# A change to a kernel

A Trainium2 kernel in raw Bass for eight cores. Each change is traced through the code before it is run; then its result is given, and at the end why.

## The inputs

From the reference program:

~~~python
D_MODEL = 1024
BATCH = 1
SEQ = 512
DEPTH = 1
N_META = 16
D_RNN = D_MODEL
N_RNN_BLOCKS = 4
RNN_BLOCK = D_RNN // N_RNN_BLOCKS
CONV_WIDTH = 4
LRU_C = 8.0
POOL_WINDOWS = (2, 4, 8, 16)
N_POOL_GROUPS = len(POOL_WINDOWS)
D_POOL = D_MODEL // 2
POOL_GROUP = D_POOL // N_POOL_GROUPS
N_BRANCH = 2
D_IN_PROJ = 2 * D_RNN + D_POOL + N_BRANCH * D_MODEL
PEER_HEADS = 8
PEER_NKEYS = 128
N_EXPERTS = PEER_NKEYS * PEER_NKEYS
PEER_DK = 256
PEER_HALF = PEER_DK // 2
PEER_TOPK = 16
PEER_TOKENS_PER_STEP = 256
ALPHA = (2.0 * DEPTH) ** 0.25
BETA = (8.0 * DEPTH) ** -0.25
LN_EPS = 1e-5
kernel_name = "hybrid_rglru_pool_peer_deepnorm"
_drawn_inputs = setup_inputs
def setup_inputs(seed: int = 0) -> dict:
    key = jax.random.key(seed)
    ks = jax.random.split(key, 26)
    f32 = jnp.float32
    nrm = lambda k, shape, scale: jax.random.normal(k, shape, f32) * scale
    L = DEPTH
    u_a = jax.random.uniform(ks[11], (L, D_RNN), f32, minval=0.9, maxval=0.999)
    a_base = u_a ** (1.0 / LRU_C)
    return {
        "x": nrm(ks[0], (BATCH, SEQ, D_MODEL), 1.0),
        "meta": nrm(ks[1], (N_META, D_MODEL), 1.0),
        "ln_in_g": 1.0 + nrm(ks[2], (D_MODEL,), 0.02),
        "ln_in_b": nrm(ks[3], (D_MODEL,), 0.02),
        "w_in": nrm(ks[4], (L, D_MODEL, D_IN_PROJ), D_MODEL ** -0.5),
        "conv_w": nrm(ks[5], (L, CONV_WIDTH, D_RNN), CONV_WIDTH ** -0.5),
        "conv_b": nrm(ks[6], (L, D_RNN), 0.01),
        "w_rg": nrm(ks[7], (L, N_RNN_BLOCKS, RNN_BLOCK, RNN_BLOCK), RNN_BLOCK ** -0.5),
        "b_rg": nrm(ks[8], (L, N_RNN_BLOCKS, RNN_BLOCK), 0.01),
        "w_ig": nrm(ks[9], (L, N_RNN_BLOCKS, RNN_BLOCK, RNN_BLOCK), RNN_BLOCK ** -0.5),
        "b_ig": nrm(ks[10], (L, N_RNN_BLOCKS, RNN_BLOCK), 0.01),
        "lru_L": jnp.log(a_base) - jnp.log1p(-a_base),
        "w_proj_a": nrm(ks[12], (L, D_RNN, D_MODEL), D_RNN ** -0.5),
        "pool_w": nrm(ks[13], (L, N_POOL_GROUPS, POOL_GROUP, POOL_GROUP), POOL_GROUP ** -0.5),
        "pool_scale": 1.0 + nrm(ks[14], (L, D_POOL), 0.02),
        "w_proj_b": nrm(ks[15], (L, D_POOL, D_MODEL), D_POOL ** -0.5),
        "w_out": nrm(ks[16], (L, D_MODEL, D_MODEL), BETA * D_MODEL ** -0.5),
        "ln1_g": 1.0 + nrm(ks[17], (L, D_MODEL), 0.02),
        "ln1_b": nrm(ks[18], (L, D_MODEL), 0.02),
        "w_q": nrm(ks[19], (L, D_MODEL, PEER_HEADS * PEER_DK), D_MODEL ** -0.5),
        "sub_keys": nrm(ks[20], (L, PEER_HEADS, 2, PEER_NKEYS, PEER_HALF), PEER_HALF ** -0.5),
        "expert_u": nrm(ks[21], (L, N_EXPERTS, D_MODEL), D_MODEL ** -0.5),
        "expert_v": nrm(ks[22], (L, N_EXPERTS, D_MODEL), BETA),
        "ln2_g": 1.0 + nrm(ks[23], (L, D_MODEL), 0.02),
        "ln2_b": nrm(ks[24], (L, D_MODEL), 0.02),
    }
def setup_inputs(seed=0):
    import zlib
    import numpy as np
    out = dict(_drawn_inputs(seed))
    spreads = {}
    factors = {'b_rg': 46.517, 'b_ig': 35.107, 'pool_scale': 3.332, 'ln2_g': 8.487, 'ln2_b': 8.286}
    for name, (base, spread) in spreads.items():
        noise = np.random.default_rng([zlib.crc32(name.encode()), seed]).standard_normal(out[name].shape)
        drawn = base * np.exp(spread * noise) if base else spread * noise
        out[name] = __import__('jax').numpy.asarray(drawn.astype(out[name].dtype))
    for name, factor in factors.items():
        out[name] = (out[name] * factor).astype(out[name].dtype)
    return out
~~~

## The kernel

This version passes the check below. Parts that the changes do not touch are left out, as marked.

~~~python
from contextlib import ExitStack
# ... lines 2 to 8 stand in the diff
AX_X = mybir.AxisListType.X
CORES = 8
P = 128
D = 1024
HD = D // 2
META = 16
N = 512
OWN = N // CORES
SEQ = META + N
C = D // P
# ... lines 19 to 21 left out
PW = OWN + 16
HEADS = 8
KEYS = 128
# ... lines 25 to 28 left out
EPS = 1e-5
LRU_C = 8.0
NEG = -3.0e38
# ... lines 32 to 51 stand in the diff
    return [(kind, k) for kind, ends in (("gla", GLA_FILL), ("glb", GLB_FILL))
            for k in range(ends[fill - 1] if fill else 0, ends[fill])]
STREAM = ([("gr", 0), ("gr", 1), ("rnn", 0), ("gr", 2), ("rnn", 1)] + [("gr", k) for k in range(3, C)]
          + logits(0) + logits(1) + [("rnn", m) for m in range(2, 5)] + [("xp", k) for k in range(C // 2)] + logits(2)
          + [("rnn", m) for m in range(5, 8)] + logits(3) + [("rnn", m) for m in range(8, 11)] + logits(4)
          + [("rnn", 11)]
          + [("yb", k) for k in range(POOL_GROUPS)] + [("ya", k) for k in range(C)]
          + [(f"q{n}", k) for n in range(len(PIECES)) for k in range(len(PIECES[n]) * C // 2)])
# ... lines 60 to 66 stand in the diff
class Steps:
    def __init__(self, eng, sem):
        self.eng, self.sem, self.n = eng, sem, 0
    def done(self, ins):
        ins.then_inc(self.sem, 1)
        self.n += 1
    def wait(self):
        self.eng.wait_ge(self.sem, self.n)
def layer(nc, xs_d, ln_d, par_d, ident_d, pair_d, sel_d, iota_d, poolw_d, wgr_d, wgl_d, wxp_d, wrnn_d,
# ... lines 76 to 82 left out
    def place(name, shape, dt, cursor=top):
        t = nc.alloc_sbuf_tensor_at(name, shape, dt, offset=cursor[0])
        cursor[0] += size(shape)
        assert cursor[0] <= nc.sbuf_usable_end, (name, cursor[0] - nc.sbuf_usable_end)
        return t
    ring = place("ring", [P, RING, D], F32)
# ... lines 89 to 96 left out
    stats = place("stats", [P, NT, 12], F32)
    mv = place("mv", [P, NT, 2], F32)
    veps = place("veps", [P, NT], F32)
    sdev = place("sdev", [P, NT], F32)
    rstd = place("rstd", [P, NT], F32)
# ... lines 102 to 108 stand in the diff
    yat = place("yat", [P, C, OWN], F32)
    tha = place("tha", [P, HD], F32)
    thb = place("thb", [P, HD], F32)
    xp = thb
    poolw = place("poolw", [P, POOL_GROUPS, P], F32)
    poolt = place("poolt", [P, POOL_GROUPS, OWN], F32)
# ... lines 115 to 153 stand in the diff
    h1t = place("h1t", [P, HD], F32, r)
    q = place("q", [P, D], F32, r)
    qt = place("qt", [P, D], F32, r)
    final = place("final", [P, HD], F32, r)
# ... lines 158 to 172 left out
    ce = place("ce", [P, ROUNDS, TOPK], F32, r)
    wsum = place("wsum", [P, ROUNDS, 2], F32, r)
    wts = place("wts", [P, SLOTS], F32, r)
# ... lines 176 to 182 stand in the diff
    with ExitStack() as ctx:
        ps = ctx.enter_context(nc.psum_tensor("ps", [P, 8, 512], F32))
        def sem(name):
            return ctx.enter_context(nc.semaphore(name))
        ring_in = [sem(f"ring_in{s}") for s in range(RING)]
        x_in = [sem(f"x_in{k}") for k in range(NT)]
        lnh_in, keys_in, wo_in, ident_in, par_in, const_in, pool_in = (
            sem(s) for s in ("lnh_in", "keys_in", "wo_in", "ident_in", "par_in", "const_in", "pool_in"))
# ... lines 191 to 212 stand in the diff
        h1t_done, h1t_act, h1t_dve, q_done, q_ready, qt_done, qt_ready, s_ready = (
            sem(s) for s in ("h1t_done", "h1t_act", "h1t_dve", "q_done", "q_ready", "qt_done", "qt_ready", "s_ready"))
        idx_ready, ce_ready, cexp_done = sem("idx_ready"), sem("ce_ready"), sem("cexp_done")
        uv_in = [sem(f"uv_in{s}") for s in range(BUFS)]
        last_v_in = sem("last_v_in")
        z_ready, gz_ready, diag_ready, v_used = (
            sem(s) for s in ("z_ready", "gz_ready", "diag_ready", "v_used"))
        out_ready, out_stored = sem("out_ready"), sem("out_stored")
        X_BANK, RI_BANK = (0, 1), (2, 3, 4)
        TR_BANK = ((6, 7), (2, 3), (4, 5), (2, 3), (4, 5))
        GR_BANK, GELT_BANK, GLA_BANK, GLB_BANK = 7, (7, 5), 6, 7
        XP_BANK, POOLT_BANK, MIXT_BANK, YB_BANK, YA_BANK, O_BANK = 5, 5, 5, 5, 4, 3
        MGT_BANK, PST_BANK, H1T_BANK = (0, 1), (1, 2), (2, 0)
        Q_BANK, QT_BANK, S_BANK, F_BANK = (3, 0, 2), (4, 1, 3), (5, 6, 4), 7
        QUARTERS = HD // 2
        def ring_slot(name):
            return POS[name] % RING
        def ring_full(name):
            return ring_in[ring_slot(name)], 16 * (POS[name] // RING + 1)
        def multiplied(kind):
            return used, max(CONSUMED[name] for name in STREAM if name[0] == kind)
        def rnn_multiplied(m):
            kind, k = RNN[m]
            return (x_done, X_AT[(k, 1)] + 1) if kind == "x" else (ri_done, 8 * k + 8)
        block = ctx.enter_context(nc.Block())
        @block.sync
        def _(sp):
            def source(name):
                kind, k = name
                rows = slice(k * P, (k + 1) * P)
                if kind == "rnn":
# ... lines 244 to 246 left out
                if kind[0] == "q":
                    return wq_d[k + sum(len(rounds) * C // 2 for rounds in PIECES[:int(kind[1])])]
                if kind in ("gla", "glb"):
                    return wgl_d["gla glb".split().index(kind), rows]
                return {"gr": wgr_d, "ya": wpa_d, "yb": wpb_d}[kind][rows]
            def stream(names):
                for name in names:
# ... lines 254 to 260 stand in the diff
                sp.dma_start(tile_rows(k), xs_d[row:row + rows, :]).then_inc(x_in[k], 16)
            for k in range(3):
                rows_in(k)
            stream(STREAM[:6])
            rows_in(3)
            stream(STREAM[6:7])
            rows_in(4)
            stream(STREAM[7:POS[("xp", 0)]])
            sp.dma_start(poolw[:, :, :], poolw_d).then_inc(pool_in, 16)
            for constant, source_d in ((pair, pair_d), (sel2, sel_d), (iota, iota_d)):
                sp.dma_start(constant[:, :], source_d).then_inc(const_in, 16)
            stream(STREAM[POS[("xp", 0)]:])
            sp.wait_ge(out_ready, 2)
            sp.dma_start(out_d.rearrange("t (h d) -> h t d", h=2), final[:, :]).then_inc(out_stored, 16)
            sp.wait_ge(out_stored, 16)
# ... lines 276 to 301 stand in the diff
                for half in range(2):
                    G.dma_start(h1dup[copy * OWN:(copy + 1) * OWN, half * HD:(half + 1) * HD],
                                h1[half * OWN:(half + 1) * OWN, :]).then_inc(h1dup_in, 16)
            for j in range(SLOTS):
# ... lines 306 to 311 left out
                if j < SLOTS - 1:
                    G.indirect_dma_start(uv[:, j % BUFS, :], None, uv_d,
                                         bass.IndirectOffsetOnAxis(ap=idx[:, j:j + 1], axis=0))\
                        .then_inc(uv_in[j % BUFS], 16)
                else:
                    rows = uv_d.rearrange("e (h d) -> (e h) d", h=2)
                    for half, arrived in enumerate((uv_in[j % BUFS], last_v_in)):
                        G.indirect_dma_start(uv[:, j % BUFS, half * D:(half + 1) * D], None, rows,
                                             bass.IndirectOffsetOnAxis(ap=last_idx[:, half:half + 1], axis=0))\
                            .then_inc(arrived, 16)
# ... lines 322 to 331 stand in the diff
                              tile[:, half * HD:(half + 1) * HD], start=start, stop=stop)
                return last
            def own_product(kind, ks, bank, stationary, total):
                for k in ks:
                    pe.wait_ge(*ring_full((kind, k)))
                    halves(bank, stationary(k), ring[:, ring_slot((kind, k)), :], k == 0, k == total - 1)\
                        .then_inc(used, 1)
            def own_rows(k):
                return ht32[:, k, PW - OWN:PW]
# ... lines 341 to 343 left out
            def row_transposes(t):
                pe.wait_ge(h_ready, t + 1)
                if t >= 3:
                    pe.wait_ge(rows_act, t - 1)
                    pe.wait_ge(rows_dve, t - 1)
                rows = TILES[t][1]
                per = C // len(TR_BANK[t])
                for b, bank in enumerate(TR_BANK[t]):
                    for k in range(per):
                        c = b * per + k
                        w = 512 // per
                        last = nc.tensor.transpose(ps[:, bank, k * w:k * w + rows],
                                                   tile_rows(t)[:, c * P:(c + 1) * P], ident[0:rows, 0:rows])
                    last.then_inc(tr_done, 1)
            def square_transposes(banks, src, done, at=0, squares=HD // P, per_bank=2, ready=None, first=None):
                for b in range(0, squares, per_bank):
                    if ready is not None:
                        pe.wait_ge(ready, b // per_bank + 1)
                    for j in range(b, min(b + per_bank, squares)):
                        out = ps[:, banks[j // per_bank], j % per_bank * P:(j % per_bank + 1) * P]
                        cols = slice(at + j * P, at + (j + 1) * P)
                        if first is None:
                            last = nc.tensor.transpose(out, src[:, cols], ident[:, :])
                        else:
                            mm(out, first[:, cols], ident[:, :], start=True, stop=False)
                            last = mm(out, src[:, cols], ident[:, :], start=False, stop=True)
                    last.then_inc(done, 1)
            def keep_warm(times, bank):
                for _ in range(times):
# ... lines 373 to 397 stand in the diff
                        if u >= len(RI_BANK):
                            pe.wait_ge(ri_evac, u - len(RI_BANK) + 1)
# ... lines 400 to 409 stand in the diff
            row_transposes(OWN_TILE)
            row_transposes(1)
            pe.wait_ge(rows_act, OWN_TILE + 1)
            pe.wait_ge(rows_dve, OWN_TILE + 1)
# ... lines 414 to 420 stand in the diff
            row_transposes(3)
            x_unit(1, 0)
# ... lines 423 to 429 stand in the diff
            square_transposes(GELT_BANK, gr, gelt_done)
            logits_of(1)
            x_chunk(2)
# ... lines 433 to 435 left out
            for k in range(C):
                name = ("xp", k // 2)
                if k % 2 == 0:
                    pe.wait_ge(*ring_full(name))
                for g in range(POOL_GROUPS):
                    if k == 0:
                        pe.wait_ge(pooled_ready, g + 1)
                    col = (k % 2) * HD + g * P
                    last = mm(ps[g % 2 * OWN:(g % 2 + 1) * OWN, XP_BANK, g // 2 * P:(g // 2 + 1) * P], pooled[g][:, k, :],
                              ring[:, ring_slot(name), col:col + P], start=k == 0 and g < 2, stop=k == C - 1 and g >= 2)
                if k % 2 == 1:
                    last.then_inc(used, 1)
# ... lines 448 to 455 left out
            for g in range(POOL_GROUPS):
                last = mm(ps[:, MIXT_BANK, g * OWN:(g + 1) * OWN], poolw[:, g, :], poolt[:, g, :],
                          start=True, stop=True)
            last.then_inc(mixt_done, 1)
# ... lines 460 to 469 left out
            for k in range(C):
                half = k // (C // 2)
                mm(ps[half * OWN:(half + 1) * OWN, O_BANK, (k % 4) * P:(k % 4 + 1) * P],
                   own_rows(k), alpha_ident[:, :], start=k % 4 == 0, stop=False)
            for c in range(C):
                pe.wait_ge(ya_ready, c + 1)
                own_product("ya", range(c, c + 1), YA_BANK, lambda k: yat[:, k, :], C)
            square_transposes(MGT_BANK, tha, mgt_done, ready=mrg_ready, first=thb)
            def chunk_of(t):
                def rows(k):
                    at = (k % 4) * P + (k // 4) * OWN
# ... lines 481 to 486 left out
            for k in range(C):
                last = halves(O_BANK, merged_rows(k), wo[:, k, :], False, k == C - 1)
            last.then_inc(o_done, 1)
# ... lines 490 to 492 left out
            mm(ps[:, PST_BANK[0], 0:2], pair[:, :], nstat[:, 0, 0:2], start=True, stop=True).then_inc(pst_done, 1)
# ... lines 494 to 499 left out
            for n, rounds in enumerate(PIECES):
                width, at = HEAD_COLS * len(rounds), HEAD_COLS * rounds[0]
                for k in range(C):
                    per = 2 // len(rounds)
                    name = (f"q{n}", k // per)
                    if k % per == 0:
                        pe.wait_ge(*ring_full(name))
                    for half in range(2):
                        col = (k % per) * 2 * width + half * width
                        last = mm(ps[half * OWN:(half + 1) * OWN, Q_BANK[n], 0:width], h1_rows(k),
                                  ring[:, ring_slot(name), col:col + width], start=k == 0, stop=k == C - 1)
                    if k % per == per - 1:
                        last.then_inc(used, 1)
                pe.wait_ge(q_ready, n + 1)
                square_transposes((QT_BANK[n],), q, qt_done, at, 2 * len(rounds), 4)
                pe.wait_ge(qt_ready, n + 1)
                pe.wait_ge(keys_in, 16)
                for i, rd in enumerate(rounds):
                    for p in range(2):
                        for half in range(2):
                            key = (4 * half + 2 * (rd % 2) + p) * KEYS
                            query = (2 * rd + p) * P + half * OWN
                            last = mm(ps[half * OWN:(half + 1) * OWN, S_BANK[n], (2 * i + p) * KEYS:(2 * i + p + 1) * KEYS],
                                      qt[:, query:query + OWN], keys[:, rd // 2, key:key + KEYS], start=True, stop=True)
                last.then_inc(s_ready, 1)
            mm(ps[:, F_BANK, :], alpha_ident[:, :], h1[:, :], start=True, stop=False)
            for j in range(SLOTS):
# ... lines 527 to 529 left out
                halves(F_BANK, diag[:, j % 2, :], uv[:, j % BUFS, D:2 * D], False, j == SLOTS - 1).then_inc(v_used, 1)
# ... lines 531 to 533 left out
            mm(ps[:, PST_BANK[1], 0:2], pair[:, :], nstat[:, 1, 0:2], start=True, stop=True).then_inc(pst_done, 1)
        @block.scalar
        def _(act):
            S_ = nc.scalar
            ch = Steps(act, act_step)
            S_.dma_start(ident[:, :], ident_d).then_inc(ident_in, 16)
            S_.dma_start(par[:, :], par_d).then_inc(par_in, 16)
            def deviation(t):
                rows = TILES[t][1]
                act.wait_ge(var_ready, t + 1)
# ... lines 544 to 563 stand in the diff
                if c >= 2:
                    act.wait_ge(conv_done, c - 1)
                S_.activation(xrp[:, c % 2, CONV - 1 + cols.start:CONV - 1 + cols.stop],
                              ps[:, X_BANK[u % 2], 0:cols.stop - cols.start], ACT.Copy).then_inc(x_evac, 1)
            act.wait_ge(one_ready, 1)
            ch.done(S_.activation(lam[:, 11, 1:2], lam[:, 11, 0:1], ACT.Sqrt))
            act.wait_ge(par_in, 16)
            deviation(OWN_TILE)
            deviation(1)
# ... lines 573 to 606 stand in the diff
                        act.wait_ge(ri_done, u + 1)
                        b = (o // 2) * C + 2 * n + o % 2
                        cols = SPAN[half]
                        S_.activation((RT, IT)[o // 2][:, (2 * n + o % 2) % 4, cols],
                                      ps[:, RI_BANK[u % len(RI_BANK)], 0:cols.stop - cols.start], ACT.Tanh,
                                      bias=halfb[:, b:b + 1], scale=0.5).then_inc(ri_evac, 1)
            def decayed(c):
                act.wait_ge(ri_evac, 8 * (c // 2) + 2 * (c % 2) + 2)
                if c >= 4:
                    act.wait_ge(ya_ready, c - 3)
                four = lam[:, 9, c:c + 1]
                ch.done(S_.activation(A[:, c % 4, :], RT[:, c % 4, :], ACT.Exp, bias=four, scale=four))
            def decay_tanh(c):
                minus = lam[:, 10, c:c + 1]
                ch.done(S_.activation(M[:, c % 4, :], RT[:, c % 4, :], ACT.Tanh, bias=minus, scale=minus))
            def squared_decay(c):
                eight, rt = lam[:, 8, c:c + 1], RT[:, c % 4, :]
                ch.wait()
                S_.activation(rt, rt, ACT.Exp, bias=eight, scale=eight).then_inc(a2_done, 1)
# ... lines 626 to 629 left out
            def multiplier(c):
                act.wait_ge(mm_done, c + 1)
                S_.activation(M[:, c % 4, :], M[:, c % 4, :], ACT.Sqrt).then_inc(mult_done, 1)
            def mixed_out():
                act.wait_ge(mixt_done, 1)
                for g in range(POOL_GROUPS):
                    S_.activation(mixt[:, g, :], ps[:, MIXT_BANK, g * OWN:(g + 1) * OWN], ACT.Copy,
                                  scale=par[:, PSC + g:PSC + g + 1]).then_inc(mixt_ready, 1)
            x_out(0, 1)
            x_out(1, 1)
            for b, bank in enumerate(GELT_BANK):
                act.wait_ge(gelt_done, b + 1)
# ... lines 642 to 656 stand in the diff
            decay(1)
            act.wait_ge(poolt_done, 1)
            S_.activation(poolt[:, :, :].rearrange("p g t -> p (g t)"), ps[:, POOLT_BANK, 0:POOL_GROUPS * OWN],
                          ACT.Copy).then_inc(poolt_ready, 1)
            for c in (4, 5):
# ... lines 662 to 669 stand in the diff
            for c in range(4):
                multiplier(c)
            x_out(6, 0)
# ... lines 673 to 682 stand in the diff
            gates_out(3, (0, 1))
            decayed(6)
            gates_out(3, (2,))
# ... lines 686 to 692 left out
            S_.activation(tha[:, :], ps[:, GLA_BANK, :], ACT.Tanh, scale=0.5).then_inc(th_ready, 1)
            act.wait_ge(*multiplied("glb"))
            S_.activation(thb[:, :], ps[:, GLB_BANK, :], ACT.Tanh, scale=0.5).then_inc(th_ready, 1)
            act.wait_ge(mgt_done, 1)
            S_.activation(mgt[:, 0:QUARTERS], ps[:, MGT_BANK[0], 0:QUARTERS], ACT.Copy, scale=0.5).then_inc(mgt_act, 1)
            def half_deviation(n):
                act.wait_ge(nvar_ready, n + 1)
                S_.activation(nstat[:, n, 7:8], nstat[:, n, 6:7], ACT.Sqrt).then_inc(nsd_ready, 1)
            half_deviation(0)
            act.wait_ge(h1t_done, 1)
            S_.activation(h1t[:, 0:QUARTERS], ps[:, H1T_BANK[0], 0:QUARTERS], ACT.Copy).then_inc(h1t_act, 1)
            for n, rounds in enumerate(PIECES):
                cols = slice(HEAD_COLS * rounds[0], HEAD_COLS * (rounds[-1] + 1))
                width = cols.stop - cols.start
                act.wait_ge(*multiplied(f"q{n}"))
                S_.activation(q[:, cols], ps[:, Q_BANK[n], 0:width], ACT.Copy).then_inc(q_ready, 1)
                act.wait_ge(qt_done, n + 1)
                S_.activation(qt[:, cols], ps[:, QT_BANK[n], 0:width], ACT.Copy).then_inc(qt_ready, 1)
            def weights_exp(rd):
                act.wait_ge(ce_ready, rd + 1)
                S_.activation(ce[:, rd, :], ce[:, rd, :], ACT.Exp).then_inc(cexp_done, 1)
            weights_exp(0)
            for j in range(SLOTS):
# ... lines 716 to 718 left out
                S_.activation(gz[:, j:j + 1], z[:, j:j + 1], ACT.Gelu_apprx_tanh).then_inc(gz_ready, 1)
            half_deviation(1)
        @block.vector
        def _(dve):
# ... lines 723 to 725 left out
            ch.done(V.memset(xrp[:, :, 0:CONV - 1], 0.0))
            ch.wait()
            def row_stats(t):
                rows = TILES[t][1]
                dve.wait_ge(x_in[t], 16)
                for h in range(2):
                    ch.done(V.bn_stats(stats[0:rows, t, 6 * h:6 * h + 6], tile_rows(t)[:, h * HD:(h + 1) * HD]))
# ... lines 733 to 735 left out
                V.tensor_scalar(veps[0:rows, t:t + 1], mv[0:rows, t, 1:2], EPS, None, ALU.add).then_inc(var_ready, 1)
            def row_norm(t):
                rows, row = TILES[t][1], tile_rows(t)
                dve.wait_ge(sd_ready, t + 1)
                ch.done(V.reciprocal(rstd[0:rows, t:t + 1], sdev[0:rows, t:t + 1]))
# ... lines 741 to 753 stand in the diff
                for c in range(C // 2, C):
                    ins = V.tensor_scalar(transposed_rows(t)[:, c, :],
                                          ps[:, TR_BANK[t][1], (c - C // 2) * P:(c - C // 2) * P + rows],
                                          par[:, GIN + c:GIN + c + 1], par[:, BIN + c:BIN + c + 1], ALU.mult, ALU.add)
                ins.then_inc(rows_dve, 1)
            row_stats(OWN_TILE)
            row_stats(1)
            row_norm(OWN_TILE)
            row_norm(1)
            dve.wait_ge(par_in, 16)
            transposed(OWN_TILE)
# ... lines 765 to 785 stand in the diff
                ch.done(V.tensor_tensor(total[:, :, window - 1:], before[:, :, window - 1:],
                                        before[:, :, window - 1 - back:PW - back], ALU.add))
                ch.wait()
                V.scalar_tensor_tensor(pooled[g][:, :, :], total[:, :, PW - OWN:], 1.0 / window, own, ALU.mult,
                                       ALU.subtract).then_inc(pooled_ready, 1)
                before = total
            def lru_constants():
                dve.wait_ge(lam_e, 1)
                e, s, z2, p = lam[:, 1, :], lam[:, 3, :], lam[:, 4, :], lam[:, 5, :]
                ch.done(V.tensor_scalar(lam[:, 2, :], e, 2.0, None, ALU.add))
                ch.done(V.tensor_scalar(halfb[:, :], par[:, BR:BR + 2 * C], 0.5, None, ALU.mult))
# ... lines 797 to 799 left out
                ch.done(V.tensor_tensor(s, s, e, ALU.mult))
                ch.wait()
                ch.done(V.tensor_tensor(z2, s, s, ALU.mult))
                ch.wait()
                ch.done(V.tensor_scalar(p, z2, 1.0 / 17.0, None, ALU.mult))
                for k in (15, 13, 11, 9, 7, 5, 3):
                    ch.wait()
                    ch.done(V.scalar_tensor_tensor(p, p, 1.0 / k, z2, ALU.add, ALU.mult))
                ch.wait()
                ch.done(V.scalar_tensor_tensor(p, p, 1.0, s, ALU.add, ALU.mult))
                ch.done(V.tensor_scalar(lam[:, 6, :], par[:, LL:LL + C], 0.0, LRU_C, ALU.min, ALU.mult))
                ch.wait()
                ch.done(V.scalar_tensor_tensor(lam[:, 8, :], p, -2.0 * LRU_C, lam[:, 6, :], ALU.mult, ALU.add))
                ch.wait()
                ch.done(V.tensor_scalar(lam[:, 9, :], lam[:, 8, :], 0.5, None, ALU.mult))
                ch.done(V.tensor_scalar(lam[:, 10, :], lam[:, 8, :], -0.5, None, ALU.mult))
                ch.wait()
                dve.sem_inc(lam_ready, 1)
# ... lines 818 to 824 stand in the diff
                w = [par[:, CW + CONV * c + k:CW + CONV * c + k + 1] for k in range(CONV)]
                ch.done(V.tensor_scalar(y, x[:, CONV - 1:], w[CONV - 1], par[:, CB + c:CB + c + 1],
                                        ALU.mult, ALU.add))
                for k in range(CONV - 2, -1, -1):
                    ch.wait()
                    ins = V.scalar_tensor_tensor(y, x[:, k:k + SEQ], w[k], y, ALU.mult, ALU.add)
                    if k:
# ... lines 832 to 845 stand in the diff
                starts = A[:, c % 4, 0:N].rearrange("p (m t) -> p m t", t=OWN)[:, 1:1 + RESETS, 0:1]
                ch.done(V.tensor_tensor(starts, starts, cut.unsqueeze(2), ALU.mult))
                V.scalar_tensor_tensor(M[:, c % 4, :], RT[:, c % 4, :], 1.0, M[:, c % 4, :], ALU.add, ALU.mult)\
                    .then_inc(mm_done, 1)
# ... lines 850 to 861 stand in the diff
                V.scalar_tensor_tensor(yat[:, c, :], M[:, c % 4, SEQ - OWN:SEQ], 0.5, gelt[:, at:at + OWN], ALU.mult,
                                       ALU.mult)\
                    .then_inc(ya_ready, 1)
# ... lines 865 to 880 stand in the diff
            recurrence(1)
# ... lines 882 to 889 stand in the diff
                    gated_input(c)
                for c in (2 * n, 2 * n + 1):
# ... lines 892 to 896 left out
            ch.done(V.scalar_tensor_tensor(thb[:, :], thb[:, :], 1.0, ps[:, YB_BANK, :], ALU.add, ALU.mult))
            dve.wait_ge(*multiplied("ya"))
            for half in range(2):
                cols = slice(half * QUARTERS, (half + 1) * QUARTERS)
                V.scalar_tensor_tensor(tha[:, cols], tha[:, cols], 1.0, ps[:, YA_BANK, cols], ALU.add, ALU.mult)\
                    .then_inc(mrg_ready, 1)
            dve.wait_ge(mgt_done, 2)
            V.tensor_scalar(mgt[:, QUARTERS:], ps[:, MGT_BANK[1], 0:QUARTERS], 0.5, None, ALU.mult).then_inc(mgt_dve, 1)
            def half_norm(n, row, bank, ready):
                st = nstat[:, n, :]
                ch.done(V.bn_stats(stats[:, n, 0:6], ps[:, bank, :]))
# ... lines 908 to 910 left out
                ch.done(V.tensor_copy(st[:, 2:4], ps[:, PST_BANK[n], 0:2]))
                ch.wait()
                ch.done(V.tensor_tensor(st[:, 4:5], st[:, 0:1], st[:, 2:3], ALU.subtract))
                ch.done(V.tensor_scalar(st[:, 5:6], st[:, 3:4], EPS, None, ALU.add))
                ch.wait()
                V.scalar_tensor_tensor(st[:, 6:7], st[:, 4:5], st[:, 4:5], st[:, 5:6], ALU.mult, ALU.add)\
                    .then_inc(nvar_ready, 1)
                dve.wait_ge(lnh_in, 32)
                ch.done(V.scalar_tensor_tensor(row, ps[:, bank, :], st[:, 2:3], lnh[:, n, 0, :],
                                               ALU.subtract, ALU.mult))
# ... lines 921 to 923 left out
                for half in range(2):
                    cols = slice(half * QUARTERS, (half + 1) * QUARTERS)
                    V.scalar_tensor_tensor(row[:, cols], row[:, cols], st[:, 8:9], lnh[:, n, 1, cols],
                                           ALU.mult, ALU.add).then_inc(ready, 1)
# ... lines 928 to 930 left out
            V.tensor_copy(h1t[:, QUARTERS:], ps[:, H1T_BANK[1], 0:QUARTERS]).then_inc(h1t_dve, 1)
            def decode(rd, at, bits):
# ... lines 933 to 960 left out
                V.scalar_tensor_tensor(idx[:, rd * TOPK + at + skip:rd * TOPK + at + 8], kk[:, 0, skip:], float(KEYS),
                                       kk[:, 1, skip:], ALU.mult, ALU.add).then_inc(idx_ready, 1)
# ... lines 963 to 966 left out
            def retrieve(rd):
                n = [rd in rounds for rounds in PIECES].index(True)
                at = 2 * (rd - PIECES[n][0])
# ... lines 970 to 1006 left out
                V.tensor_scalar(ce[:, rd, :], cv[:, :], cv[:, 0:1], None, ALU.subtract).then_inc(ce_ready, 1)
# ... lines 1008 to 1095 left out
    for core in range(CORES):
        rows = META + OWN * (core + 1)
# ... lines 1098 to 1111 left out
~~~

## The check

Each version is built for the chip and then run in the instruction-level simulator with its race detector on. The run must end, and the outputs must be finite and agree with the reference within bounds. A version can fail by a data race, a semaphore race, a deadlock, NaN or inf, wrong values, a read of memory that it has not written, or a refusal by the build. The simulator fills memory that was never written with NaN and refuses most reads of bytes that still belong to an earlier tile. The race detector takes semaphore waits and drains, with what follows from them, as order. Queue order serves between TensorE's matmuls and transposes, except in the row-tile case below; on another engine it does not order a compute instruction's write after an earlier compute instruction's read, whatever the distance. It also counts as data races, when nothing orders them, two engines on one PSUM bank and 32-partition quadrant, reads included; two matmuls from different row tiles of one tiling mode into one bank and quadrant; and two Pool instructions in which different Q7 cores both read or both write the same 16 partitions, the cores being counted from each operand's start partition. A wait on an engine's compute instruction covers its earlier compute instructions. Most reads of SBUF or PSUM bytes last written under another tensor's name are refused, padding included.

## Change 1, to the kernel above

~~~diff
--- before.py
+++ after.py
@@ -2,7 +2,6 @@
 import concourse.bass as bass
 from concourse import mybir
 F32 = mybir.dt.float32
-F32R = mybir.dt.float32r
 U32 = mybir.dt.uint32
 ALU = mybir.AluOpType
 ACT = mybir.ActivationFunctionType
@@ -32,20 +31,19 @@
 TILES = ((SEQ - OWN, OWN), (0, P), (P, P), (2 * P, P), (3 * P, SEQ - OWN - 3 * P))
 NT = len(TILES)
 OWN_TILE = 0
-SPLIT_ORDER = (1, 2, 0, 3, 4)
 SPAN = (slice(0, 2 * P), slice(2 * P, SEQ))
 X_UNITS = [(0, 0), (1, 0), (0, 1), (1, 1)] + [(c, half) for c in range(2, C) for half in range(2)]
 X_AT = {unit: u for u, unit in enumerate(X_UNITS)}
 CW, CB, BR, BI, LL, PSC, GIN, BIN, MASK = 0, 32, 40, 48, 56, 64, 68, 76, 84
 RESETS = N // OWN - 1
 NPAR = MASK + RESETS
-RING = 16
+RING = 18
 BUFS = 8
 PIECES = ((0,), (1,), (2, 3))
 HEAD_COLS = 2 * P
 GLA_FILL = (2, 3, 5, C, C)
 GLB_FILL = (0, 0, 0, 4, C)
-POOL_PRODUCTS = (6, 7)
+WO_AFTER = 12
 RETRIEVE_AT = {6 + TOPK * rd: rd + 1 for rd in range(ROUNDS - 1)}
 WARM = (16, 8, 16, 3, 8)
 def logits(fill):
@@ -60,7 +58,7 @@
 POS = {name: i for i, name in enumerate(STREAM)}
 CONSUMED = {}
 for _name in STREAM:
-    CONSUMED[_name] = 1 + sum((other[0] == "rnn") == (_name[0] == "rnn") for other in STREAM[:POS[_name]])
+    CONSUMED[_name] = 1 + sum(other[0] != "rnn" for other in STREAM[:POS[_name]])
 RNN = [("x", 0), ("x", 1), ("x", 2), ("x", 3), ("g", 0), ("x", 4), ("x", 5), ("g", 1), ("x", 6), ("x", 7),
        ("g", 2), ("g", 3)]
 RNN_AT = {name: m for m, name in enumerate(RNN)}
@@ -102,7 +100,6 @@
     nstat = place("nstat", [P, 2, 10], F32)
     h1 = place("h1", [P, HD], F32)
     htown = place("htown", [P, D], F32)
-    ht32 = place("ht32", [P, C, PW], F32)
     gr = place("gr", [P, HD], F32)
     gelt = gr
     mgt = gr
@@ -115,39 +112,30 @@
     mixt = place("mixt", [P, POOL_GROUPS, OWN], F32)
     region = top[0]
     r = [region]
-    ht_hi = place("ht_hi", [P, C, SEQ], F32R, r)
-    ht_lo = place("ht_lo", [P, C, SEQ], F32R, r)
-    whi = place("whi", [P, 2, D], F32R, r)
-    wlo = place("wlo", [P, 2, D], F32R, r)
+    ht = place("ht", [P, C, SEQ], F32, r)
+    ht32 = ht[:, :, SEQ - PW:SEQ]
     xrp = place("xrp", [P, 2, CONV - 1 + SEQ], F32, r)
-    xc_hi = place("xc_hi", [P, 4, SEQ], F32R, r)
-    xc_lo = place("xc_lo", [P, 4, SEQ], F32R, r)
     at_x = [r[0]]
-    X = place("X", [P, C, SEQ], F32, r)
-    at_a = r[0]
+    X = place("X", [P, 4, SEQ], F32, r)
     A = place("A", [P, 4, SEQ], F32, r)
-    at_m = [r[0]]
+    at_m = r[0]
     M = place("M", [P, 4, SEQ], F32, r)
     at_late = [r[0] + 2 * SEQ * 4]
     RT = place("RT", [P, 4, SEQ], F32, r)
     at_later = [r[0] + 2 * SEQ * 4]
     IT = place("IT", [P, 4, SEQ], F32, r)
+    wo = place("wo", [P, C, D], F32, r)
     pooled = [place(f"pooled{g}", [P, C, OWN], F32, (at_late, at_later)[g // 2]) for g in range(POOL_GROUPS)]
-    sums = place("sums", [P, 2, C, PW], F32, [at_a])
+    sums = place("sums", [P, 2, C, PW], F32, [at_m])
     assert 2 * C * PW <= 4 * SEQ and 2 * C * OWN <= 2 * SEQ
     htok = place("htok", [P, NT - 1, D], F32, at_x)
+    assert at_x[0] <= at_m
     def tile_rows(t):
         rows = TILES[t][1]
         return htown[0:rows, :] if t == OWN_TILE else htok[0:rows, t - 1, :]
-    h32 = place("h32", [P, 2, C, P], F32, at_m)
-    assert at_x[0] <= at_a and at_m[0] <= at_a + 8 * SEQ * 4
     def transposed_rows(t):
-        rows = TILES[t][1]
-        return ht32[:, :, PW - OWN:PW] if t == OWN_TILE else h32[:, (t - 1) % 2, :, 0:rows]
-    r = [region]
-    wo = place("wo", [P, C, D], F32, r)
-    assert r[0] <= region + 2 * C * SEQ * 4
-    r_after_wo = r
+        row, rows = TILES[t]
+        return ht[:, :, row:row + rows]
     r = [region]
     h1dup = place("h1dup", [P, D], F32, r)
     junk = place("junk", [P, D], F32, r)
@@ -176,7 +164,6 @@
     z = place("z", [P, SLOTS], F32, r)
     gz = place("gz", [P, SLOTS], F32, r)
     diag = place("diag", [P, 2, OWN], F32, r)
-    r = [max(r[0], r_after_wo[0])]
     lnh = place("lnh", [P, 2, 2, HD], F32, r)
     keys = place("keys", [P, 2, D], F32, r)
     uv = place("uv", [P, BUFS, 2 * D], F32, r)
@@ -191,22 +178,18 @@
         o_done, h1dup_in = sem("o_done"), sem("h1dup_in")
         alpha_ready = sem("alpha_ready")
         used = sem("used")
-        rnn_hi, rnn_split = sem("rnn_hi"), sem("rnn_split")
         dve_step, act_step = sem("dve_step"), sem("act_step")
         one_ready = sem("one_ready")
         var_ready, sd_ready, h_ready = sem("var_ready"), sem("sd_ready"), sem("h_ready")
-        tr_done, rows_act, rows_dve, ht_hi_done, ht_split = (
-            sem(s) for s in ("tr_done", "rows_act", "rows_dve", "ht_hi_done", "ht_split"))
+        tr_done, rows_act, rows_dve = (sem(s) for s in ("tr_done", "rows_act", "rows_dve"))
         gr_ready, gelt_done, gelt_ready, th_ready = (
             sem(s) for s in ("gr_ready", "gelt_done", "gelt_ready", "th_ready"))
         lam_e, lam_ready = sem("lam_e"), sem("lam_ready")
-        x_done, x_evac, conv_done, xc_hi_done, xc_split = (
-            sem(s) for s in ("x_done", "x_evac", "conv_done", "xc_hi_done", "xc_split"))
+        x_done, x_evac, conv_done = (sem(s) for s in ("x_done", "x_evac", "conv_done"))
         ri_done, ri_evac, gi_done, a2_done, mm_done, mult_done, ya_ready = (
             sem(s) for s in ("ri_done", "ri_evac", "gi_done", "a2_done", "mm_done", "mult_done", "ya_ready"))
         pooled_ready, xp_ready, poolt_done, poolt_ready, mixt_done, mixt_ready = (
             sem(s) for s in ("pooled_ready", "xp_ready", "poolt_done", "poolt_ready", "mixt_done", "mixt_ready"))
-        b_ready = sem("b_ready")
         mrg_ready, mgt_done, mgt_act, mgt_dve = (sem(s) for s in ("mrg_ready", "mgt_done", "mgt_act", "mgt_dve"))
         pst_ready, pst_done, nvar_ready, nsd_ready, h1_ready = (
             sem(s) for s in ("pst_ready", "pst_done", "nvar_ready", "nsd_ready", "h1_ready"))
@@ -254,7 +237,10 @@
                     i = POS[name]
                     if i >= RING:
                         last = STREAM[i - RING]
-                        sp.wait_ge(rnn_split if last[0] == "rnn" else used, CONSUMED[last])
+                        if last[0] == "rnn":
+                            sp.wait_ge(*rnn_multiplied(last[1]))
+                        else:
+                            sp.wait_ge(used, CONSUMED[last])
                     sp.dma_start(ring[:, i % RING, :], source(name)).then_inc(ring_in[i % RING], 16)
             def rows_in(k):
                 row, rows = TILES[k]
@@ -276,26 +262,13 @@
         @block.gpsimd
         def _(pool):
             G = nc.gpsimd
-            for m in range(len(RNN)):
-                raw = ring[:, ring_slot(("rnn", m)), :]
-                pool.wait_ge(*ring_full(("rnn", m)))
-                if m >= 2:
-                    pool.wait_ge(*rnn_multiplied(m - 2))
-                G.tensor_scalar(whi[:, m % 2, :], raw, 1.0, 0.0, ALU.mult, ALU.add).then_inc(rnn_hi, 1)
-                pool.wait_ge(rnn_hi, m + 1)
-                G.tensor_tensor(wlo[:, m % 2, :], raw, whi[:, m % 2, :].bitcast(F32), ALU.subtract)\
-                    .then_inc(rnn_split, 1)
-            pool.wait_ge(x_done, len(X_UNITS))
+            pool.wait_ge(x_done, WO_AFTER)
             for k in range(C):
                 G.dma_start(wo[:, k, :], wo_d[k * P:(k + 1) * P, :]).then_inc(wo_in, 16)
             pool.wait_ge(*rnn_multiplied(len(RNN) - 1))
             for half in range(2):
                 G.dma_start(lnh[half * OWN:(half + 1) * OWN, :, :, :].rearrange("p n k d -> p (n k d)"),
                             ln_d[half:half + 1, :].partition_broadcast(OWN)).then_inc(lnh_in, 16)
-            for c in POOL_PRODUCTS:
-                pool.wait_ge(mult_done, c + 1)
-                pool.wait_ge(gi_done, c + 1)
-                G.tensor_tensor(X[:, c, :], X[:, c, :], M[:, c % 4, :], ALU.mult).then_inc(b_ready, 1)
             G.dma_start(keys[:, :, :], keys_d).then_inc(keys_in, 16)
             pool.wait_ge(h1_ready, 2)
             for copy in range(2):
@@ -322,10 +295,6 @@
         @block.tensor
         def _(pe):
             mm = nc.tensor.matmul
-            def three(out, lhi, llo, rhi, rlo, start, stop):
-                mm(out, lhi, rhi, start=start, stop=False)
-                mm(out, lhi, rlo, start=False, stop=False)
-                return mm(out, llo, rhi, start=False, stop=stop)
             def halves(bank, stationary, tile, start, stop):
                 for half in range(2):
                     last = mm(ps[half * OWN:(half + 1) * OWN, bank, :], stationary,
@@ -373,25 +342,23 @@
                     nc.tensor.transpose(ps[:, bank, 0:P], ident[:, :], ident[:, :])
             def x_unit(c, half):
                 u, m = X_AT[(c, half)], RNN_AT[("x", c)]
-                pe.wait_ge(rnn_split, m + 1)
+                pe.wait_ge(*ring_full(("rnn", m)))
                 if u >= 2:
                     pe.wait_ge(x_evac, u - 1)
                 cols = SPAN[half]
                 out = ps[:, X_BANK[u % 2], 0:cols.stop - cols.start]
+                tile = ring[:, ring_slot(("rnn", m)), :]
                 for k in range(C):
-                    if u == 0 and k == C // 2:
-                        pe.wait_ge(ht_split, 4)
-                    w = slice(k * P, (k + 1) * P)
-                    last = three(out, whi[:, m % 2, w], wlo[:, m % 2, w], ht_hi[:, k, cols], ht_lo[:, k, cols],
-                                 k == 0, k == C - 1)
+                    last = mm(out, tile[:, k * P:(k + 1) * P], ht[:, k, cols], start=k == 0, stop=k == C - 1)
                 last.then_inc(x_done, 1)
             def x_chunk(c):
                 x_unit(c, 0)
                 x_unit(c, 1)
             def gates_of(n):
                 m = RNN_AT[("g", n)]
-                pe.wait_ge(rnn_split, m + 1)
-                pe.wait_ge(xc_split, 2 * n + 2)
+                pe.wait_ge(*ring_full(("rnn", m)))
+                pe.wait_ge(conv_done, 2 * n + 2)
+                tile = ring[:, ring_slot(("rnn", m)), :]
                 for o in range(4):
                     for half in range(2):
                         u = 8 * n + 2 * o + half
@@ -400,10 +367,8 @@
                         cols = SPAN[half]
                         for kc in range(2):
                             at = (o // 2) * 512 + kc * 256 + (o % 2) * P
-                            x = (2 * n + kc) % 4
-                            last = three(ps[:, RI_BANK[u % len(RI_BANK)], 0:cols.stop - cols.start],
-                                         whi[:, m % 2, at:at + P], wlo[:, m % 2, at:at + P],
-                                         xc_hi[:, x, cols], xc_lo[:, x, cols], kc == 0, kc == 1)
+                            last = mm(ps[:, RI_BANK[u % len(RI_BANK)], 0:cols.stop - cols.start],
+                                      tile[:, at:at + P], X[:, (2 * n + kc) % 4, cols], start=kc == 0, stop=kc == 1)
                         last.then_inc(ri_done, 1)
             pe.wait_ge(ident_in, 16)
             keep_warm(WARM[0], X_BANK[0])
@@ -414,7 +379,8 @@
             own_product("gr", range(2), GR_BANK, own_rows, C)
             row_transposes(2)
             own_product("gr", range(2, 4), GR_BANK, own_rows, C)
-            pe.wait_ge(ht_split, 3)
+            pe.wait_ge(rows_act, 3)
+            pe.wait_ge(rows_dve, 3)
             x_unit(0, 0)
             own_product("gr", range(4, 5), GR_BANK, own_rows, C)
             own_product("gr", range(5, 6), GR_BANK, own_rows, C)
@@ -423,7 +389,8 @@
             row_transposes(4)
             own_product("gr", range(6, C), GR_BANK, own_rows, C)
             logits_of(0)
-            pe.wait_ge(ht_split, 2 * NT)
+            pe.wait_ge(rows_act, NT)
+            pe.wait_ge(rows_dve, NT)
             x_unit(0, 1)
             x_unit(1, 1)
             pe.wait_ge(gr_ready, 1)
@@ -544,20 +511,11 @@
                 S_.activation(sdev[0:rows, t:t + 1], veps[0:rows, t:t + 1], ACT.Sqrt).then_inc(sd_ready, 1)
             def transposed(t):
                 rows = TILES[t][1]
-                if t >= 3:
-                    act.wait_ge(ht_split, 2 * (SPLIT_ORDER.index(t - 2) + 1))
                 act.wait_ge(tr_done, 2 * t + 1)
                 for c in range(C // 2):
                     ins = S_.activation(transposed_rows(t)[:, c, :], ps[:, TR_BANK[t][0], c * P:c * P + rows],
                                         ACT.Identity, bias=par[:, BIN + c:BIN + c + 1], scale=par[:, GIN + c:GIN + c + 1])
                 ins.then_inc(rows_act, 1)
-            def rows_high(t):
-                row, rows = TILES[t]
-                for b in range(2):
-                    act.wait_ge((rows_act, rows_dve)[b], t + 1)
-                    chunks = slice(b * C // 2, (b + 1) * C // 2)
-                    S_.activation(ht_hi[:, chunks, row:row + rows], transposed_rows(t)[:, chunks, :], ACT.Copy)\
-                        .then_inc(ht_hi_done, 1)
             def x_out(c, half):
                 u, cols = X_AT[(c, half)], SPAN[half]
                 act.wait_ge(x_done, u + 1)
@@ -573,34 +531,22 @@
             transposed(OWN_TILE)
             transposed(1)
             deviation(2)
-            rows_high(1)
             transposed(2)
-            rows_high(2)
-            rows_high(OWN_TILE)
             deviation(3)
             x_out(0, 0)
             transposed(3)
             deviation(4)
-            rows_high(3)
             x_out(1, 0)
             transposed(4)
-            rows_high(4)
-            S_.activation(ht32[:, :, 0:PW - OWN], transposed_rows(4)[:, :, TILES[4][1] - (PW - OWN):], ACT.Copy)\
-                .then_inc(rows_act, 1)
             act.wait_ge(*multiplied("gr"))
             S_.activation(gr[:, :], ps[:, GR_BANK, :], ACT.Gelu_apprx_tanh).then_inc(gr_ready, 1)
             ch.done(S_.activation(lam[:, 0, :], par[:, LL:LL + C], ACT.Abs))
             ch.wait()
             S_.activation(lam[:, 1, :], lam[:, 0, :], ACT.Exp, scale=-1.0).then_inc(lam_e, 1)
-            def xc_high(c):
-                act.wait_ge(conv_done, c + 1)
-                if c >= 4:
-                    act.wait_ge(ri_done, 8 * ((c - 4) // 2) + 8)
-                S_.activation(xc_hi[:, c % 4, :], X[:, c, :], ACT.Copy).then_inc(xc_hi_done, 1)
             def gates_out(n, outputs=range(4)):
                 if n >= 2:
                     act.wait_ge(mm_done, 2 * n - 2)
-                    act.wait_ge(gi_done, 2 * n - 2)
+                    act.wait_ge(ya_ready, 2 * n - 2)
                 for o in outputs:
                     for half in range(2):
                         u = 8 * n + 2 * o + half
@@ -642,15 +588,11 @@
                 S_.activation(gelt[:, b * QUARTERS:(b + 1) * QUARTERS], ps[:, bank, 0:QUARTERS], ACT.Copy)\
                     .then_inc(gelt_ready, 1)
             x_out(2, 0)
-            xc_high(0)
-            xc_high(1)
             x_out(2, 1)
             x_out(3, 0)
             x_out(3, 1)
             act.wait_ge(lam_ready, 1)
             gates_out(0)
-            for c in (2, 3):
-                xc_high(c)
             decay(0)
             act.wait_ge(*multiplied("xp"))
             S_.activation(xp[:, 0:QUARTERS], ps[:, XP_BANK, 0:QUARTERS], ACT.Copy).then_inc(xp_ready, 1)
@@ -662,8 +604,6 @@
                 x_out(c, 0)
                 x_out(c, 1)
             gates_out(1)
-            for c in (4, 5):
-                xc_high(c)
             for c in (2, 3):
                 decay(c)
             mixed_out()
@@ -673,10 +613,8 @@
             x_out(6, 1)
             ch.done(S_.activation(lam[:, 11, 1:2], lam[:, 11, 0:1], ACT.Tanh))
             x_out(7, 0)
-            xc_high(6)
             x_out(7, 1)
             gates_out(2, range(3))
-            xc_high(7)
             gates_out(2, (3,))
             decay(4)
             decay(5)
@@ -741,13 +679,6 @@
                 ch.wait()
                 V.tensor_scalar(row, row, mv[0:rows, t, 0:1], rstd[0:rows, t:t + 1], ALU.subtract, ALU.mult)\
                     .then_inc(h_ready, 1)
-            def rows_low(t):
-                row, rows = TILES[t]
-                for b in range(2):
-                    dve.wait_ge(ht_hi_done, 2 * SPLIT_ORDER.index(t) + b + 1)
-                    chunks = slice(b * C // 2, (b + 1) * C // 2)
-                    V.tensor_tensor(ht_lo[:, chunks, row:row + rows], transposed_rows(t)[:, chunks, :],
-                                    ht_hi[:, chunks, row:row + rows].bitcast(F32), ALU.subtract).then_inc(ht_split, 1)
             def transposed(t):
                 rows = TILES[t][1]
                 dve.wait_ge(tr_done, 2 * t + 2)
@@ -765,21 +696,17 @@
             row_stats(2)
             row_norm(2)
             transposed(1)
-            rows_low(1)
             transposed(2)
-            rows_low(2)
-            rows_low(OWN_TILE)
             row_stats(3)
             row_norm(3)
             row_stats(4)
             transposed(3)
             row_norm(4)
-            rows_low(3)
             transposed(4)
-            rows_low(4)
             dve.wait_ge(ident_in, 16)
             V.tensor_scalar(alpha_ident[:, :], ident[:, :], ALPHA, None, ALU.mult).then_inc(alpha_ready, 1)
-            dve.wait_ge(rows_act, NT + 1)
+            dve.wait_ge(rows_act, NT)
+            dve.wait_ge(rows_dve, NT)
             before, own = ht32, ht32[:, :, PW - OWN:]
             for g, window in enumerate(WINDOWS):
                 total, back = sums[:, g % 2, :, :], window // 2
@@ -818,7 +745,10 @@
             cut = par[:, MASK:MASK + RESETS]
             def conv(c):
                 dve.wait_ge(x_evac, X_AT[(c, 1)] + 1)
-                x, y = xrp[:, c % 2, :], X[:, c, :]
+                if c >= 4:
+                    dve.wait_ge(ri_done, 8 * ((c - 4) // 2) + 8)
+                    dve.wait_ge(gi_done, c - 3)
+                x, y = xrp[:, c % 2, :], X[:, c % 4, :]
                 halo = x[:, OWN:OWN + RESETS * OWN].rearrange("p (m t) -> p m t", t=OWN)[:, :, 0:CONV - 1]
                 ch.done(V.tensor_tensor(halo, halo, cut.unsqueeze(2).to_broadcast([P, RESETS, CONV - 1]), ALU.mult))
                 ch.wait()
@@ -832,14 +762,9 @@
                         ch.done(ins)
                     else:
                         ins.then_inc(conv_done, 1)
-            def xc_low(c):
-                dve.wait_ge(xc_hi_done, c + 1)
-                V.tensor_tensor(xc_lo[:, c % 4, :], X[:, c, :], xc_hi[:, c % 4, :].bitcast(F32), ALU.subtract)\
-                    .then_inc(xc_split, 1)
             def gated_input(c):
                 dve.wait_ge(ri_evac, 8 * (c // 2) + 4 + 2 * (c % 2) + 2)
-                dve.wait_ge(xc_split, c + 1)
-                V.scalar_tensor_tensor(X[:, c, :], IT[:, c % 4, :], 1.0, X[:, c, :], ALU.add, ALU.mult)\
+                V.scalar_tensor_tensor(IT[:, c % 4, :], IT[:, c % 4, :], 1.0, X[:, c % 4, :], ALU.add, ALU.mult)\
                     .then_inc(gi_done, 1)
             def squared_multiplier(c):
                 dve.wait_ge(a2_done, c + 1)
@@ -850,12 +775,9 @@
             def recurrence(c):
                 dve.wait_ge(mult_done, c + 1)
                 dve.wait_ge(gi_done, c + 1)
-                if c in POOL_PRODUCTS:
-                    dve.wait_ge(b_ready, POOL_PRODUCTS.index(c) + 1)
-                else:
-                    ch.done(V.tensor_tensor(X[:, c, :], X[:, c, :], M[:, c % 4, :], ALU.mult))
-                    ch.wait()
-                ch.done(V.tensor_tensor_scan(M[:, c % 4, :], A[:, c % 4, :], X[:, c, :], 0.0, ALU.mult, ALU.add))
+                ch.done(V.tensor_tensor(IT[:, c % 4, :], IT[:, c % 4, :], M[:, c % 4, :], ALU.mult))
+                ch.wait()
+                ch.done(V.tensor_tensor_scan(M[:, c % 4, :], A[:, c % 4, :], IT[:, c % 4, :], 0.0, ALU.mult, ALU.add))
                 ch.wait()
                 dve.wait_ge(gelt_ready, 2)
                 at = (c % 4) * P + (c // 4) * OWN
@@ -865,16 +787,12 @@
             dve.wait_ge(par_in, 16)
             conv(0)
             conv(1)
-            xc_low(0)
-            xc_low(1)
             lru_constants()
             for n in range(2):
                 conv(2 * n + 2)
                 conv(2 * n + 3)
                 for c in (2 * n, 2 * n + 1):
                     gated_input(c)
-                xc_low(2 * n + 2)
-                xc_low(2 * n + 3)
                 for c in (2 * n, 2 * n + 1):
                     squared_multiplier(c)
             recurrence(0)
@@ -882,8 +800,6 @@
             conv(6)
             recurrence(2)
             conv(7)
-            xc_low(6)
-            xc_low(7)
             recurrence(3)
             for n in (2, 3):
                 for c in (2 * n, 2 * n + 1):
~~~

### Trace

1. The hunks in order.
   - F32R, SPLIT_ORDER and POOL_PRODUCTS go; RING goes from 16 to 18; WO_AFTER = 12 arrives.
   - CONSUMED counts only non-rnn names.
   - ht32 becomes a slice of one F32 `ht`. ht_hi/lo, whi/wlo, xc_hi/lo and h32 go.
   - X shrinks to 4 slots, sums moves from A to M, and wo moves behind IT.
   - `r = [max(r[0], r_after_wo[0])]` before lnh goes, so lnh, keys and uv shift.
   - The split semaphores and b_ready go.
   - sp frees rnn slots by `rnn_multiplied`. gpsimd drops the splits and products.
   - PE uses single F32 products on `ring`, `ht` and `X`.
   - ACT and DVE drop the high/low steps. conv gains waits, gated_input writes IT, and recurrence multiplies IT.

2. Ring. Positions are gr0 0, gr1 1, rnn0 2, gr2 3, rnn1 4, gr3 to gr7 5-9, logits 10-12, rnn2-4 13-15, xp 16-19. Position 18 reuses slot 0 (gr0, used 1). Position 20 reuses rnn0 and waits x_done X_AT[(0,1)]+1 = 3; position 22 reuses rnn1 and waits x_done 4. Units 0 to 3 need rnn0, rnn1 and rows, while the PE work before them uses positions up to 11. No cycle here. For non-rnn names CONSUMED keeps its old value, since it counted non-rnn predecessors already.

3. ht readiness. `x_unit(0, 0)` reads columns 0:256, which are tiles 1 and 2. `rows_act >= 3` and `rows_dve >= 3` cover tiles 0, 1, 2. `x_unit(0, 1)` reads 256:528 after both reach 5. own_rows reads 464:528 after OWN_TILE. Sums read from column 448 after both reach NT. Every column is written under the name ht before its read.

4. Early aliases, as byte offsets from region: ht 0-16896, xrp to about 21150, X to 29600, A to 38050, M to 46500, RT to 54940, IT to 63390, wo to 96160 (rounded for padding). htok is 16384 bytes over X and A (16896 together), so `assert at_x[0] <= at_m` holds. Does conv(0) overwrite htok while PE still transposes it? conv(0) waits x_evac 3, which follows unit 2, which is behind all row transposes on PE; that is ordered. sums takes 5120 bytes of M. ACT's first M write is in decay, after `act.wait_ge(lam_ready, 1)`, and that increment follows DVE's `ch.wait()` behind the pooling code. Closed there.

5. X with four slots. conv(4) writes slot 0 and waits ri_done 8 and gi_done 1; conv(5) waits 8 and 2; conv(6) waits 16 and 3; conv(7) waits 16 and 4. ri_done 8 means gates_of(0) has finished reading slots 0 and 1, and gi_done c-3 covers gated_input(c-4). On DVE, gated_input for 0 and 1 is issued before conv(4), and conv(6) follows recurrence(1), so the waits can be met.

6. IT. `gates_out(2)` rewrites slots 0 and 1 after `ya_ready >= 2`. ya_ready comes after the scan that reads IT, so it covers the product too. n = 3 waits 4, met by recurrence(3) on DVE, whose multiplier is issued earlier on ACT. Those waits order IT and form no visible cycle.

7. New operands. F32 matmuls have widths of 256 and 272, under 512, and write PSUM in one bank. `starts` and the scan stay in SBUF. The bitcasts are gone with their tensors. All legal.

8. wo. Its DMA starts at x_done 12 and writes 63390-96160, past every first-phase tensor. No conflict in this phase. uv is gathered only after indices derived from h1, hence after o_done.

9. lnh and keys. Where do they lie now? The second cursor starts at region: h1dup 4096, junk 4096, h1t 2048, q 4096, qt 4096, final 2048 give 20480. Then ce 256, wsum 32, wts 256, z and gz 512 and diag 512 give 22048, plus the left-out placements. Call the start of lnh S, so S >= 22048.

10. An upper bound on S. Behind S come lnh 8192, keys 8192 and uv 8*2048*4 = 65536, or 81920 in all. The Trainium skill's SBUF page gives 224 KiB active and about 208 KiB usable. Even with all 229376 bytes, subtracting ring 18*4096 = 73728 and 81920 leaves 73728. The larger printed placements before region (h1 2048, htown 4096, gr 2048, yat 2048, tha and thb 4096, poolw 2048, poolt and mixt 2048) take 18432 more, so S <= 55296. With 208 KiB it is at most 38912. If the kernel builds, lnh starts between 22048 and about 38.9 KB, inside X, A or the first bytes of M.

11. Build space. The old first phase spanned about 122016 bytes and fitted. The fixed part grows by 8192 - 2560 = 5632, so at least about 116380 remain, against 96160 for the first phase and S + 81920 for the second. It fits for S up to about 34.4 KB. The left-out lines hide the exact sum, but no refusal shows.

12. When is lnh written? `pool.wait_ge(*rnn_multiplied(len(RNN) - 1))` is RNN[11] = ("g", 3), so ri_done 32. The lnh DMAs follow at once, and `G.dma_start(keys...)` next, the b_ready products and their waits on mult_done and gi_done being gone. ri_done 32 says that PE has finished reading X, not that DVE has.

13. What is still live? `gated_input(6)` waits ri_evac 24+4+0+2 = 30 and then reads X slot 2; `gated_input(7)` waits 32 and reads slot 3. ri_evac 32 itself comes after ri_done 32. Slots 2 and 3 are 25376-29600. With S = 22048 lnh covers 22048-30240, both slots. Could a larger S escape? From 29600 on it lands on A, which ACT writes in `decayed(6)` and `decayed(7)` and DVE scans in recurrence(6) and (7), or on M beyond that. lnh and keys together span 16384 bytes, which from any permitted S cover live parts of X, A or M.

14. Does any wait order these with the DMA? The pool queue waits on no ya_ready, gi_done or mult_done before the DMA. DVE waits lnh_in only in half_norm, after the recurrences. The accesses are unordered both ways. The old layout put lnh at or above region + 32768, and the removed max() held it there among operands that ri_done 32 had already retired.

15. Weighing. The lnh DMA writing over X/A/M while gated_input or the recurrences still use them is unordered on every schedule. If the DMA lands early, DVE would also read lnh bytes under the name X or A, but the detector should name the conflict first. Ring, conv and IT hold. The forecast is a data race.

Verdict before the run: it fails with a data race (chance of passing: 12 in 100).

### Result

The version failed with a data race.

~~~text
RaceCondition: Single-core race (core 0)
WRITE(lnh_114) without proper synchronization with prior op READ(X_75) which is DVE instruction #150, but this WRITE is only synchronized with DVE instructions through #143. The current op is SDMA packets on SWDGE queue 0 (qPoolDynamic) engines 0,1,2,3,4,5,6,7,8,9,10,11,12,13,14,15 (#8 on engine 0).
Prior Instruction I-2134 : DVE TensorScalarPtr wait:S[ri_evac]>=30 out=[dt.float32@IT_79_set+1056:[[2112, 128], [1, 528]]] in=[dt.float32@IT_79_set+1056:[[2112, 128], [1, 528]], 1, dt.float32@X_75_set+1056:[[2112, 128], [1, 528]]] op0=AluOpType.add reverse0=False op1=AluOpType.mult reverse1=False apply_transpose=False is_tensor_scalar_addr=False is_scalar_tensor_tensor=True is_tensor_tensor_scan=False negate_second_output=False  update:S[gi_done]++1
Current Instruction I-262 :  PL DMACopy wait:S[ri_done]>=32 out=[dt.float32@lnh_114_set:[[2048, 64], [1, 2048]]] in=[dt.float32@ln_d_set:[[0, 64], [1, 2048]]] queue=qPoolDynamic mode=Copy oob_is_err=True cce_op=AluOpType.bypass single_packet=False ant_dge_precooked=False  update:S[lnh_in]+=16
~~~

## Trying a fix

Steps 12 to 14 found this: the WRITE of lnh_114 after ri_done>=32 meets the READ of X_75 in DVE #150, `gated_input(6)`, waiting ri_evac>=30, while that WRITE is ordered only through #143. With lnh and keys placed here, the repair is to hold them until the last DVE use of X, A and M.

~~~diff
--- before.py
+++ after.py
@@ -267,4 +267,5 @@
                 G.dma_start(wo[:, k, :], wo_d[k * P:(k + 1) * P, :]).then_inc(wo_in, 16)
             pool.wait_ge(*rnn_multiplied(len(RNN) - 1))
+            pool.wait_ge(ya_ready, C)
             for half in range(2):
                 G.dma_start(lnh[half * OWN:(half + 1) * OWN, :, :, :].rearrange("p n k d -> p (n k d)"),
~~~

`ya_ready` reaches 8 with the last recurrence, so the wait covers every gated_input, multiplier, scan and output product on DVE, and through their waits the ACT writes. Nothing before that count needs lnh or keys: DVE asks for lnh_in in half_norm and PE for keys_in after the q products, so no cycle appears. The remaining risk is a second alias or a ring fault behind the first one; the printed placements and waits show none. Chance of passing: 86 in 100.

The patched version passed the check.

The run confirms that the added wait leaves no race and no deadlock; the patched version was not run on a chip. The patch cures the fault: `ya_ready` at 8 follows the last DVE use of X, A and M, for lnh and keys alike. It gives up the overlap of both loads with the last recurrences. The `rnn_multiplied` wait before it is now implied, so the new wait could have replaced it.

## Why change 1 failed

The rule comes from the message and from the Trainium skill's architecture page: engines synchronize only through semaphores, so a wait on one engine's reads retires another engine's only where those are ordered before the increments that the wait counts. Here the wait for `ri_done` at 32 covered DVE only through #143, and `gated_input(6)` is #150.

Before the change, `r = [max(r[0], r_after_wo[0])]` held lnh at region+32768 or higher. There ht_lo, whi and wlo were already retired by that wait, and X lay much higher.

A chip could be harmed too, since the DMA may land in X before DVE reads it.

The trace in hindsight. The forecast of a data race was right, and steps 12 to 14 decided it. Step 13 names the reported instruction exactly.

Steps 9 to 11 rested on left-out placements and gave only bounds for the start of lnh. The result narrows these: an overlap with X slot 2 needs a start between region+22048 and about region+27488, and the build accepted the sizes.

The keys DMA has no report of its own. With lnh in that range keys starts at region+30240 or higher, past the end of X, over bytes of A or M, so a second race there is likely. The patched version does not have it, because the keys DMA follows the added wait on the same queue of instructions.

To carry over. When an edit shrinks one phase's tensors or drops a `max` on a placement cursor, recompute which live tensor each aliased buffer now covers, and check that the wait before its DMA covers every engine that still uses those bytes.
